# A change to a kernel

A Trainium2 kernel in raw Bass. Each change is traced through the code before it is run; then its result is given, and at the end why.

## The inputs

From the reference program:

~~~python
D_MODEL = 1024
BATCH = 1
SEQ = 256
DEPTH = 2
N_MIXERS = 2
N_A_LAYERS = (DEPTH + 1) // 2
N_B_LAYERS = DEPTH // 2
RMS_EPS = 1e-6
RWKV_HEAD = 64
RWKV_HEADS = D_MODEL // RWKV_HEAD
LORA_DECAY = 64
LORA_AAA = 64
LORA_GATE = 160
RWKV_GN_EPS = 64e-5
N_SHIFT = 6
RET_HEADS = 4
RET_QK = D_MODEL // RET_HEADS
RET_V = 2 * RET_QK
RET_CHUNK = 128
ROPE_BASE = 10000.0
D_FF = 2816
N_EXPERTS = 8
TOP_K = 2
D_FF_EXPERT = 3584
kernel_name = "hybrid_rwkv7_retnet_moe"
_drawn_inputs = setup_inputs
def setup_inputs(seed: int = 0) -> dict:
    key = jax.random.key(seed)
    ks = iter(jax.random.split(key, 48))
    D = D_MODEL
    NA, NB = N_A_LAYERS, N_B_LAYERS
    H, N = RWKV_HEADS, RWKV_HEAD
    def nrm(shape, scale):
        return jax.random.normal(next(ks), shape, jnp.float32) * scale
    def uni(shape, lo, hi):
        return jax.random.uniform(next(ks), shape, jnp.float32, lo, hi)
    inp = {}
    inp["x"] = nrm((BATCH, SEQ, D), 1.0)
    inp["norm_mix"] = 1.0 + nrm((DEPTH, D), 0.02)
    inp["norm_ffn"] = 1.0 + nrm((DEPTH, D), 0.02)
    inp["norm_final"] = 1.0 + nrm((D,), 0.02)
    inp["a_mu"] = uni((NA, N_SHIFT, D), 0.0, 1.0)
    inp["a_wr"] = nrm((NA, D, D), D ** -0.5)
    inp["a_wk"] = nrm((NA, D, D), D ** -0.5)
    inp["a_wv"] = nrm((NA, D, D), D ** -0.5)
    inp["a_wo"] = nrm((NA, D, D), D ** -0.5)
    inp["a_w0"] = uni((NA, D), -6.0, 1.0)
    inp["a_w1"] = nrm((NA, D, LORA_DECAY), D ** -0.5)
    inp["a_w2"] = nrm((NA, LORA_DECAY, D), 0.1 * LORA_DECAY ** -0.5)
    inp["a_a0"] = nrm((NA, D), 0.1)
    inp["a_a1"] = nrm((NA, D, LORA_AAA), D ** -0.5)
    inp["a_a2"] = nrm((NA, LORA_AAA, D), 0.1 * LORA_AAA ** -0.5)
    inp["a_g1"] = nrm((NA, D, LORA_GATE), D ** -0.5)
    inp["a_g2"] = nrm((NA, LORA_GATE, D), LORA_GATE ** -0.5)
    inp["a_kk"] = 0.85 + nrm((NA, D), 0.05)
    inp["a_ka"] = 1.0 + nrm((NA, D), 0.05)
    inp["a_rk"] = nrm((NA, H, N), 0.1)
    inp["a_gn_w"] = 1.0 + nrm((NA, D), 0.02)
    inp["a_gn_b"] = nrm((NA, D), 0.02)
    inp["b_wq"] = nrm((NB, D, RET_HEADS * RET_QK), D ** -0.5)
    inp["b_wk"] = nrm((NB, D, RET_HEADS * RET_QK), D ** -0.5)
    inp["b_wv"] = nrm((NB, D, RET_HEADS * RET_V), D ** -0.5)
    inp["b_wg"] = nrm((NB, D, RET_HEADS * RET_V), D ** -0.5)
    inp["b_wo"] = nrm((NB, RET_HEADS * RET_V, D), (RET_HEADS * RET_V) ** -0.5)
    inp["f_w1"] = nrm((NA, D, D_FF), D ** -0.5)
    inp["f_w3"] = nrm((NA, D, D_FF), D ** -0.5)
    inp["f_w2"] = nrm((NA, D_FF, D), D_FF ** -0.5)
    inp["m_router"] = nrm((NB, D, N_EXPERTS), D ** -0.5)
    inp["m_w1"] = nrm((NB, N_EXPERTS, D, D_FF_EXPERT), D ** -0.5)
    inp["m_w3"] = nrm((NB, N_EXPERTS, D, D_FF_EXPERT), D ** -0.5)
    inp["m_w2"] = nrm((NB, N_EXPERTS, D_FF_EXPERT, D), D_FF_EXPERT ** -0.5)
    return inp
def setup_inputs(seed=0):
    import zlib
    import numpy as np
    out = dict(_drawn_inputs(seed))
    spreads = {}
    factors = {'norm_final': 2.992, 'a_w1': 4.64, 'a_w2': 4.962}
    for name, (base, spread) in spreads.items():
        noise = np.random.default_rng([zlib.crc32(name.encode()), seed]).standard_normal(out[name].shape)
        drawn = base * np.exp(spread * noise) if base else spread * noise
        out[name] = __import__('jax').numpy.asarray(drawn.astype(out[name].dtype))
    for name, factor in factors.items():
        out[name] = (out[name] * factor).astype(out[name].dtype)
    return out
~~~

## The kernel

This version passes the check below. Parts that the changes do not touch are left out, as marked.

~~~python
import math
from contextlib import ExitStack
import numpy as np
import concourse.bass as bass
from concourse import mybir
F32 = mybir.dt.float32
F32R = mybir.dt.float32r
I32 = mybir.dt.int32
ALU = mybir.AluOpType
ACT = mybir.ActivationFunctionType
AX = mybir.AxisListType
P = 128
D = 1024
T = 256
KT = D // P
TT = T // P
EPS = 1e-6
GN_EPS = 64e-5
NH, HN = 16, 64
NP = NH // 2
CH = 64
NC = T // CH
LEVELS = 6
# ... lines 24 to 29 left out
SLOT = 4096
R_UNIT = 1024
R_RING = 8
R_UNITS = 3 * KT
UNIT = 2048
RING = 6
# ... lines 36 to 56 left out
Q_COLS = Q_LEV + (LEVELS - 1) * 64
def const_tables():
# ... lines 59 to 75 left out
    for lv in range(LEVELS):
        b = 2 << lv
        same = (r // b) == (k // b)
        low = same & (r % b >= b // 2) & (k % b < b // 2)
# ... lines 80 to 97 left out
def build(nc, x, consts, qconsts, tabs, params, rows, rstream, pstream, mstream, out):
    ctx = ExitStack()
    with ctx:
        def sb(name, cols, dt=F32):
            return ctx.enter_context(nc.sbuf_tensor(name, [P, cols], dt))
# ... lines 103 to 111 stand in the diff
        workr = sb("workr", WORK, F32R)
        h = sb("h", TT * D)
        cst = sb("cst", C_COLS)
        par = sb("par", P_COLS)
        small = sb("small", 256)
        route = sb("route", 384)
        itab = sb("itab", 16, I32)
        sent = nc.dram_tensor("sent", ((NI + 1) * P, D), F32, kind="Internal").ap()
# ... lines 120 to 128 stand in the diff
        def pair(i):
            n = i % (M_PAIRS if i >= PRE else PAIRS)
            base, at = (pairs_r, n * 2 * UNIT) if n < PAIRS else (workr, 12288 + (n - PAIRS) * 2 * UNIT)
            return base[:, at:at + UNIT], base[:, at + UNIT:at + 2 * UNIT]
        def vec(v, k):
            return par[:, v * KT + k:v * KT + k + 1]
# ... lines 135 to 150 stand in the diff
        BKh = blk(8, 2).rearrange("p (n c k) -> p n c k", n=NP, c=NC)
        UV = blk(12, 2).rearrange("p (c h v) -> p c h v", c=NC, h=NH)
        gtok = blk(14).rearrange("p (t d) -> p t d", t=TT)
        vtok_r = blk(15).rearrange("p (t d) -> p t d", t=TT)
        AR = blk(16, 2).rearrange("p (n c x t) -> p n c x t", n=NP, c=NC, x=2)
        ygT = fm(blk(16))
        Qm = [blk(n).rearrange("p (h t) -> p h t", h=NH) for n in (4, 5, 8, 9)]
# ... lines 158 to 160 left out
        for n in (6, 10):
            whole = blk(n, 2)
            part = [whole[:, i * 1024:(i + 1) * 1024] for i in range(4)]
# ... lines 164 to 176 stand in the diff
        lora2, gate2a, gate2b = (lora_sb[:, 768 + n * D:768 + (n + 1) * D] for n in range(3))
        wo2 = blk(6, 2)
        gC = small[:, 64:96]
# ... lines 180 to 221 left out
        nil = wk(24576, 512)
# ... lines 223 to 245 left out
        s_gm = sem("gained_residual_ready")
        s_rr = sem("routing_root_ready")
        s_dg = sem("root_diagonals_ready")
# ... lines 249 to 254 stand in the diff
        s_wo = [sem(f"rwkv_output_weights_{c}") for c in range(2)]
        s_wf = sem("rwkv_output_weights_used")
        s_u = sem("normed_tile_ready")
        s_dx = sem("token_difference_ready")
        s_pad = sem("normed_pad_zeroed")
        s_mx = [sem(f"mix_{n}_tile_ready") for n in "rwkvag"]
        s_kt = sem("key_tile_projected")
        s_rt = sem("receptance_tile_projected")
        s_rs = sem("scan_restarts_ready")
        s_gi = sem("inverse_cumulated_decay_ready")
        s_ge = sem("cumulated_decay_exponentiated")
        s_w = [sem(f"weights_{i}") for i in range(RING)]
# ... lines 267 to 279 left out
        s_pj = sem("projection_ready")
        s_pe = sem("projection_stored")
        s_kkr = sem("kk_raw_ready")
        s_sq = sem("kk_squared")
        s_pz = sem("pool_zeroed")
        s_g = sem("cumulated_decay_ready")
        s_BK = sem("BK_ready")
# ... lines 287 to 293 left out
        s_ja = sem("core_stored_by_scalar")
# ... lines 295 to 324 left out
        s_nil = sem("zero_tile_ready")
# ... lines 326 to 348 left out
        s_m1 = sem("moe_silu_ready")
        s_ma = sem("moe_act_ready")
        s_ye = sem("expert_output_stored")
# ... lines 352 to 360 stand in the diff
        jobs += [("Q", 1, 0)]
        jobs += [("W", 1, 1), ("Q", 1, 1), ("T", 1, 1), ("X", 0, 0), ("R", 1, 1),
                 ("W", 1, 2), ("U", 0, 0), ("T", 1, 2), ("S", 0, 0), ("R", 1, 2),
                 ("W", 1, 3), ("X", 1, 0), ("T", 1, 3), ("U", 1, 0), ("R", 1, 3),
                 ("W", 1, 4), ("S", 1, 0), ("T", 1, 4), ("Y", 0, 0), ("R", 1, 4),
                 ("W", 1, 5), ("Q", 2, 0), ("Q", 2, 1), ("R", 1, 5),
                 ("X", 2, 0), ("Q", 3, 0), ("U", 2, 0), ("Q", 3, 1), ("S", 2, 0),
# ... lines 368 to 371 left out
        slot_of = {j: last_slots[j] if j in last_slots else (n + 2) % 4 for n, j in enumerate(jobs)}
        before = {j: next((i for i in reversed(jobs[:n]) if slot_of[i] == slot_of[j]), None) for n, j in enumerate(jobs)}
        stores = {"V": "a", "B": "a", "T": "a", "R": "a", "Y": "a", "M": "d", "N": "d", "Z": "d", "Q": "d", "W": "d", "S": "d",
                  "X": "ad", "U": "ad", "G": "ad"}
        count = {}
# ... lines 377 to 382 stand in the diff
            return [(s_ja if who == "a" else s_jd, count[job, who]) for who in stores[job[0]]]
        def made(job):
            return s_job, number[job] + 1
        def jbank(job, half=None):
            s = 2 * slot_of[job]
            if half is None:
                return ps[:, s:s + 2, :].rearrange("p b n -> p (b n)")
            return ps[:, s + half, :]
# ... lines 391 to 423 left out
        def _(sp):
            for t in range(TT):
                sp.dma_start(hv[:, t, :], x[:, t, :]).then_inc(s_x[t], 16)
            for i in range(R_UNITS):
# ... lines 428 to 433 left out
                if 0 <= n < KT - 1:
                    sp.wait_ge(s_kt, n + 1)
                elif n == KT - 1:
                    sp.wait_ge(s_pj, J_K + 4)
                elif KT <= n < 2 * KT - 1:
                    sp.wait_ge(s_rt, n - KT + 1)
                elif n == 2 * KT - 1:
                    sp.wait_ge(s_pj, J_RB + 2)
                k, w = i % KT, (2, 4, 6)[i // KT]
                sp.dma_start(r_unit(i).rearrange("p (c n) -> p c n", c=2),
                             rstream[w:w + 2, :, k * 512:(k + 1) * 512].rearrange("c p n -> p c n")
                             ).then_inc(s_ra[i % R_RING], 16)
            for c in range(2):
                if c:
                    sp.wait_ge(*made(("U", 1, 0)))
                else:
                    sp.wait_ge(*made(("V", 7, 0)))
                sp.dma_start(wo2 if c else slot(0), rstream[8 + c]).then_inc(s_wo[c], 16)
            sp.wait_ge(s_ygT, 4)
            for i in (0, 1, 4, 5, 2, 3):
                if i == 2:
                    sp.wait_ge(s_acc, 3)
                sp.dma_start(unit(i), pstream[i]).then_inc(s_w[i % RING], 16)
            peeled = (PRE - RING) % RING
            for i in range(RING, RING + peeled):
                sp.wait_ge(s_lo, i - RING + 1)
                sp.dma_start(unit(i), pstream[i]).then_inc(s_w[i % RING], 16)
            with sp.Fori(0, (PRE - RING - peeled) // RING) as g:
                for j in range(RING):
                    i = RING + peeled + j
                    sp.wait_ge(s_lo, g * RING + (i - RING + 1))
                    sp.dma_start(unit(i), pstream[bass.ds(g * RING + i, 1), :, :].rearrange(
                        "a p n -> p (a n)")).then_inc(s_w[i % RING], 16)
            with sp.Fori(0, NE * E_UNITS // RING) as g:
                for j in range(RING):
                    i = PRE + j
                    sp.wait_ge(s_lo, g * RING + (i - RING + 1))
                    sp.dma_start(unit(i), mstream[bass.ds(g * RING + j, 1), :, :].rearrange(
                        "a p n -> p (a n)")).then_inc(s_w[i % RING], 16)
            sp.wait_ge(s_tabr, 1)
            extras = sp.value_load(itab[0:1, 0:1], min_val=0, max_val=EXTRA)
            for n in range(EXTRA):
                with sp.If(extras > n):
                    e = sp.value_load(itab[0:1, n + 1:n + 2], min_val=0, max_val=NE - 1)
                    base = PRE + (NE + n) * E_UNITS
                    with sp.Fori(0, E_UNITS // RING) as g:
                        for j in range(RING):
                            i = base + j
                            sp.wait_ge(s_lo, g * RING + (i - RING + 1))
                            sp.dma_start(unit(i), mstream[bass.ds(e * E_UNITS + g * RING + j, 1), :, :]
                                         .rearrange("a p n -> p (a n)")).then_inc(s_w[i % RING], 16)
# ... lines 485 to 491 left out
        def _(pool):
            chain = [0]
            def link(ins):
# ... lines 495 to 525 stand in the diff
                pool.wait_ge(s_uv, c + 1)
            for done in stored(("Z", 0, 0)):
                pool.wait_ge(*done)
            pool.wait_ge(s_uv, NC)
            v4 = vtok_r.rearrange("p t (h v) -> p (t h) v", h=NH)
            link(nc.gpsimd.tensor_tensor(v4, v4, bon.rearrange("p t h -> p (t h)").unsqueeze(2).to_broadcast(
                [P, TT * NH, HN]), ALU.mult))
            link(nc.gpsimd.tensor_tensor(vtok_r, vtok_r, gnb.unsqueeze(1).to_broadcast([P, TT, D]), ALU.add))
            nc.gpsimd.tensor_tensor(vtok_r, vtok_r, gtok, ALU.mult).then_inc(s_cb, 1)
            nc.gpsimd.tensor_tensor(gtok, gtok, gnw.unsqueeze(1).to_broadcast([P, TT, D]), ALU.mult).then_inc(s_cb, 1)
# ... lines 536 to 538 left out
            nc.gpsimd.tensor_tensor(y0, y0, gsum.unsqueeze(2).to_broadcast([P, NH, HN]), ALU.subtract).then_inc(s_gc0, 1)
# ... lines 540 to 544 left out
            nc.gpsimd.tensor_tensor(y0f, y0f, vtok_r[:, 0, :], ALU.add).then_inc(s_yg, 1)
# ... lines 546 to 570 left out
        def _(a):
# ... lines 572 to 575 left out
            def norm_squares():
# ... lines 577 to 580 left out
                act_f(sd[:, 0:2], rstd[:, 0:2], ACT.Sqrt).then_inc(s_sd, 1)
# ... lines 582 to 586 left out
            def root(n):
                a.wait_ge(s_ms, n + 1)
                act_f(sd[:, 2 * n:2 * n + 2], rstd[:, 2 * n:2 * n + 2], ACT.Sqrt).then_inc(s_sd, 1)
            def norm_high(n, v, c):
                a.wait_ge(s_nt, turns_for(n, c))
                for k in range(4 * c, 4 * c + 4):
                    act_f(uT2[n][:, k, 0, :], turned(n, k), ACT.Copy, scale=vec(v, k)).then_inc(s_uTa, 1)
            def split(i):
                a.wait_ge(s_w[i % RING], 16 * (i // RING + 1))
                if i >= PAIRS:
                    a.wait_ge(s_pu, i - PAIRS + 1)
                act_f(pair(i)[0], unit(i), ACT.Copy).then_inc(s_hi, 1)
            norm_squares()
            a.dma_start(qc, qconsts).then_inc(s_q, 16)
            a.dma_start(gnw, rows[0:1, :].to_broadcast([P, D])).then_inc(s_q, 16)
            a.dma_start(gnb, rows[1:2, :].to_broadcast([P, D])).then_inc(s_q, 16)
            def take(j):
                a.wait_ge(s_pj, j + 1)
# ... lines 605 to 624 stand in the diff
                for j, dst, v in ((J_WA + 2 * q, dT, V_W0), (J_WA + 2 * q + 1, aT, V_A0)):
                    b = take(j)
                    for i in range(2):
                        k = 2 * q + i
                        ins = act_f(fm(dst)[:, k, :], b[:, i * T:(i + 1) * T], ACT.Sigmoid, bias=vec(v, k))
                    ins.then_inc(s_pe, 1)
            a.wait_ge(s_g, 1)
            act_f(giT, gT, ACT.Exp, scale=math.exp(-0.5)).then_inc(s_gi, 1)
            a.wait_ge(s_gi, 1)
# ... lines 634 to 649 stand in the diff
                    elif kind in "TR":
                        act_f(sets[c][kind].rearrange("p c n s -> p (c n s)"), jbank(j), ACT.Copy).then_inc(s_ja, 1)
                    elif kind == "X":
                        act_f(Xst[0:64].rearrange("p n v -> p (n v)"), jbank(j, 0)[0:64, :], ACT.Copy).then_inc(s_ja, 1)
                    elif kind == "U":
                        act_f(UV[up:up + 64, c, 0::2, :], jbank(j, 0)[up:up + 64, :].rearrange("p (n v) -> p n v", n=NP),
                              ACT.Copy).then_inc(s_ja, 1)
                    elif kind == "Y":
                        act_f(yS[:, c].rearrange("p (n x) v -> p x n v", x=2),
                              jbank(j).rearrange("p (x n v) -> p x n v", x=2, n=NP), ACT.Copy).then_inc(s_ja, 1)
                    elif kind == "G":
                        act_f(ygT[:, 0:4, c * P:(c + 1) * P], jbank(j, 0).rearrange("p (k s) -> p k s", k=4),
                              ACT.Copy).then_inc(s_ygT, 1)
# ... lines 663 to 666 left out
                if number[j] == gn_root_after or j == ("Y", 1, 0):
                    a.wait_ge(s_gv, 1 if number[j] == gn_root_after else 2)
                    act_f(gsd, gvar, ACT.Sqrt).then_inc(s_gs, 1)
# ... lines 670 to 679 left out
            def ffn_high(f):
                a.wait_ge(s_fa, f + 1)
                act_f(hTh[:, f, :], a32[:, f % 2, :], ACT.Copy).then_inc(s_fah, 1)
            a.wait_ge(s_nil, 1)
            for f in range(FT):
# ... lines 685 to 687 left out
                act_f(low2[:, f % 2], hidden_banks(f)[:, :, T:2 * T], ACT.Copy).then_inc(s_fc, 1)
# ... lines 689 to 695 left out
                if f % 2 and f // 2 < FILLS:
                    for rows_, done in ((sent, s_zero), (back, s_yw)):
                        n = (NI + 1) * P // FILLS
                        a.dma_start(rows_[f // 2 * n:(f // 2 + 1) * n, :].rearrange("(p i) (b d) -> p (i b) d", p=P, b=2),
                                    nil.unsqueeze(1).to_broadcast([P, 2 * n // P, 512])).then_inc(done, 16)
# ... lines 701 to 716 left out
            for j in rjobs:
                kind, i, who = j
                bank = ps[:, rnum[j[:2]] % 8, :]
                if kind == "o":
# ... lines 721 to 726 left out
                    if i % 4 == 3:
                        a.wait_ge(s_om, i // 4 + 1)
                        act_f(rsd[:, i - 3:i + 1], rss[:, i - 3:i + 1], ACT.Sqrt).then_inc(s_or, 1)
                elif kind in "vg":
# ... lines 731 to 736 left out
                    act_f(dst[:, i % 2, (i // 2) * 512:(i // 2 + 1) * 512], bank,
                          ACT.Copy if kind == "v" else ACT.Silu, scale=sd[:, 4 + i % 2:5 + i % 2]).then_inc(s_rA, 1)
# ... lines 739 to 828 left out
            for c in range(2):
                a.wait_ge(s_lo6, c + 1)
                act_f(yh[:, c * 512:(c + 1) * 512], ps[:, 4 + c, :], ACT.Copy).then_inc(s_yh, 1)
# ... lines 832 to 838 left out
            act_f(sd[:, 8:10], rstd[:, 8:10], ACT.Sqrt).then_inc(s_sd, 1)
        @block.vector
        def _(v):
            chain = [0]
            V = nc.vector
            def link(ins):
                chain[0] += 1
                ins.then_inc(d_step, 1)
                v.wait_ge(d_step, chain[0])
# ... lines 848 to 853 left out
            def norm_low(n, vn, c):
                for k in range(4 * c, 4 * c + 4):
                    v.wait_ge(s_uTa, 8 * (n - 1) + 2 * (k // 2) + 2)
                    V.scalar_tensor_tensor(out=uT2[n][:, k, 1, :], in0=turned(n, k), scalar=vec(vn, k),
                                           in1=uT2[n][:, k, 0, :].bitcast(F32), op0=ALU.mult,
                                           op1=ALU.subtract).then_inc(s_uTd, 1)
# ... lines 860 to 879 left out
            def split(i):
                v.wait_ge(s_hi, i + 1)
                V.tensor_tensor(pair(i)[1], unit(i), pair(i)[0].bitcast(F32), ALU.subtract).then_inc(s_lo, 1)
# ... lines 883 to 890 left out
            def normed(k):
                if k % 2 == 0:
                    v.wait_ge(s_nt, k // 2 + 1)
                V.scalar_tensor_tensor(out=uP[:, k, 1:T + 1], in0=ps[:, 4 + k // 2, (k % 2) * T:(k % 2 + 1) * T],
                                       scalar=vec(V_NM0, k), in1=rrow0, op0=ALU.mult, op1=ALU.mult).then_inc(s_u, 1)
            def difference(k):
                v.wait_ge(s_u, k + 1)
                V.tensor_tensor(dxT[:, k, :], uP[:, k, 0:T], uP[:, k, 1:T + 1], ALU.subtract).then_inc(s_dx, 1)
            def mixed(n, k):
# ... lines 900 to 909 stand in the diff
            for n in (MG, MR, MV):
                for k in range(KT):
                    mixed(n, k)
            v.wait_ge(s_pe, J_K + 4)
# ... lines 914 to 919 stand in the diff
            link(V.tensor_tensor(kkT, kkT, sqT, ALU.mult))
            v.wait_ge(s_pe, J_WA + 7)
# ... lines 922 to 927 stand in the diff
            link(V.scalar_tensor_tensor(out=kmT, in0=kmT, scalar=1.0, in1=kT, op0=ALU.add, op1=ALU.mult))
# ... lines 929 to 934 stand in the diff
                                    ALU.mult).then_inc(s_BK, 1)
            c3 = lambda z: z.rearrange("p (c t) -> p c t", t=CH)
            A3 = AR.rearrange("p n c x t -> p (n c) x t")
            v.wait_ge(s_ge, 1)
            V.tensor_copy(gC.unsqueeze(2), gT.rearrange("p (c t) -> p c t", t=CH)[:, :, CH - 1:CH])
            v.wait_ge(s_pe, J_G + 4)
            V.scalar_tensor_tensor(out=A3[:, :, 0, 1:CH], in0=c3(kkT)[:, :, 1:CH], scalar=-1.0,
                                   in1=c3(gT)[:, :, 0:CH - 1], op0=ALU.mult, op1=ALU.mult).then_inc(s_AR, 1)
            V.tensor_scalar(A3[:, :, 0, 0:1], c3(kkT)[:, :, 0:1], -1.0, None, ALU.mult).then_inc(s_AR, 1)
            v.wait_ge(s_pe, J_RB + 2)
            V.tensor_tensor(A3[:, :, 1, :], c3(rT), c3(gT), ALU.mult).then_inc(s_AR, 1)
# ... lines 946 to 952 left out
            def group_norm(t, step):
# ... lines 954 to 957 left out
                if step == 0:
                    for done in stored(("Y", t, 0)):
                        v.wait_ge(*done)
# ... lines 961 to 977 left out
                else:
                    V.tensor_tensor(yf, yf, vtok_r[:, t, :], ALU.add).then_inc(s_yg, 1)
            def first_group_norm(step):
                y = yS[:, 0]
                if step == 0:
                    for done in stored(("Y", 0, 0)):
                        v.wait_ge(*done)
# ... lines 985 to 996 left out
            for j in jobs:
                kind, c, n = j
                if "d" in stores[kind] and kind != "S":
                    v.wait_ge(*made(j))
                if kind == "Z":
                    V.tensor_copy(bon.rearrange("p t h -> p (t h)"), jbank(j)[:, 0:32]).then_inc(s_jd, 1)
# ... lines 1003 to 1006 left out
                elif kind in "MN":
# ... lines 1008 to 1010 left out
                    else:
                        V.tensor_tensor(s["Rf"], b3, wide(Q_UP0, 16), ALU.mult)
                        V.tensor_tensor(s["Mf"], b3, wide(Q_MU, 16), ALU.mult).then_inc(s_jd, 1)
                        if c == 0:
                            v.wait_ge(s_jd, count[j, "d"])
# ... lines 1016 to 1020 left out
                elif kind == "X":
                    V.tensor_copy(Xst[64:128].rearrange("p n v -> p (n v)"), jbank(j, 1)[64:128, :]).then_inc(s_jd, 1)
# ... lines 1023 to 1321 left out
            for c in range(2):
                cs = slice(c * 512, (c + 1) * 512)
                v.wait_ge(s_yh, c + 1)
                V.tensor_tensor(yl[:, cs], ps[:, 4 + c, :], yh[:, cs].bitcast(F32), ALU.subtract).then_inc(s_ylo, 1)
# ... lines 1326 to 1345 left out
        def _(pe):
            owed = []
            def M(*args, **kw):
                ins = nc.tensor.matmul(*args, **kw)
                if owed:
                    ins.then_inc(owed.pop(), 1)
                return ins
# ... lines 1353 to 1378 left out
            def M3(dst, left, right, start, stop, **kw):
                M(dst, left[0], right[0], start=start, stop=False, **kw)
                M(dst, left[0], right[1], start=False, stop=False, **kw)
                return M(dst, left[1], right[0], start=False, stop=stop, **kw)
# ... lines 1383 to 1390 left out
                return ps[:, j % 8, :]
            def arrived(i):
                pe.wait_ge(s_ra[i % R_RING], 16 * (i // R_RING + 1))
# ... lines 1394 to 1404 stand in the diff
                    ins.then_inc(s_kt, 1)
            pe.wait_ge(s_u, KT)
            pe.wait_ge(s_l1, 16)
            l1 = lora1.rearrange("p (k n) -> p k n", k=KT)
            b = job(J_T1)
            for k in range(KT):
                for m, n in enumerate((MW, MA)):
                    pe.wait_ge(s_mx[n], k + 1)
                    ins = M(b[64 * m:64 * m + 64, 0:T], l1[:, k, 64 * m:64 * m + 64], mix[n][:, k, :],
                            start=(k == 0), stop=(k == KT - 1))
            ins.then_inc(s_pj, 1)
            for m in range(2):
                b = job(J_G1 + m)
                for k in range(KT):
                    pe.wait_ge(s_mx[MG], k + 1)
                    ins = M(b[0:32 if m else P, 0:T], l1[:, k, 128 + P * m:256 + 32 * m], mix[MG][:, k, :], start=(k == 0),
                            stop=(k == KT - 1))
                ins.then_inc(s_pj, 1)
            pe.wait_ge(s_sq, 1)
            pe.wait_ge(s_q, 48)
            for n in range(4):
                M(job(J_SS + n), qc[:, Q_BO:Q_BO + P], sqT[:, n * 512:(n + 1) * 512], start=True,
# ... lines 1427 to 1439 stand in the diff
                        ins.then_inc(s_rt, 1)
            receptance(0, J_RA)
            pe.wait_ge(s_l2, 16)
            pe.wait_ge(s_pe, J_T1 + 1)
            for q in range(4):
                pair_of = [job(J_WA + 2 * q + m) for m in range(2)]
                for i in range(2):
                    k = 2 * q + i
                    for m in range(2):
                        r = slice(64 * m, 64 * m + 64)
                        ins = M(pair_of[m][:, i * T:(i + 1) * T], lora2[r, k * P:(k + 1) * P], lor[r, :], start=True, stop=True)
                        if i:
                            ins.then_inc(s_pj, 1)
# ... lines 1453 to 1455 left out
            banks = [job(J_G + q) for q in range(4)]
# ... lines 1457 to 1459 left out
            for q in range(4):
                t, n, r = q % 2, q // 2, slice(32 * q, 32 * q + 32)
                M(banks[q], sg2[r, t * P:(t + 1) * P], gate2b[r, n * 512:(n + 1) * 512], start=False,
                  stop=True).then_inc(s_pj, 1)
# ... lines 1464 to 1473 left out
            def wait_stored(job):
                for done in stored(job):
                    pe.wait_ge(*done)
# ... lines 1477 to 1499 left out
            for j in jobs:
# ... lines 1501 to 1506 left out
                    mixer_output(2)
                if number[j] < 4:
                    pe.wait_ge(s_pe, (J_WA + 8, J_RB + 2, J_G + 3, J_G + 4)[number[j]])
# ... lines 1510 to 1521 stand in the diff
                    for i in range(2):
                        for x_ in range(NC - 1):
                            ins = nc.tensor.transpose(jbank(j, i)[:, x_ * P:(x_ + 1) * P], BKh[:, 2 * c + i, x_, :], ident)
                elif kind == "Z":
                    pe.wait_ge(s_z, 1)
                    for t in range(TT):
                        for p_ in range(NP):
# ... lines 1529 to 1539 left out
                elif kind in "MN":
                    if j == ("M", 0, 0):
                        pe.wait_ge(s_BK, 4)
# ... lines 1543 to 1558 left out
                elif kind == "X":
                    wait_stored(("Q", c, 0))
                    wait_stored(("Q", c, 1))
# ... lines 1562 to 1590 left out
                elif kind == "Y":
# ... lines 1592 to 1594 left out
                    for hd in range(NH):
                        p_ = hd // 2
                        for i in range(2):
                            o = slice(64 * i, 64 * i + 64)
                            ins = M(jbank(j, hd % 2)[o, p_ * 64:(p_ + 1) * 64], Qm[2 * c + i][:, place(hd), 64:128],
                                    UV[:, 2 * c + i, hd, :], start=(p_ == 0 and c == 0 and i == 0), stop=True,
                                    skip_group_check=True)
# ... lines 1602 to 1616 left out
            for f in range(FT):
# ... lines 1618 to 1623 left out
                for i, k in order:
# ... lines 1625 to 1633 left out
                    ins = M(bank[:, 0:T], w[1][:, k, i, :], uT2[1][:, k, 0, :], start=False, stop=(k == KT - 1),
                            skip_group_check=True)
# ... lines 1636 to 1776 left out
            def router(t, c):
                for k in range(4 * c, 4 * c + 4):
                    ins = M(ps[:, 3, 8 * t:8 * t + 8], uT3[:, k, t * P:(t + 1) * P],
                            par[:, P_ROUTER + 8 * k:P_ROUTER + 8 * k + 8], start=(k == 0 and t == 0), stop=(k == KT - 1),
                            skip_group_check=True)
# ... lines 1782 to 1905 left out
def kernel(**inputs):
# ... lines 1907 to 1909 left out
    def cols(w, n=512):
# ... lines 1911 to 1954 left out
~~~

## The check

Each version is built for the chip and then run in the instruction-level simulator with its race detector on. The run must end, and the outputs must be finite and agree with the reference within bounds. A version can fail by a data race, a semaphore race, a deadlock, NaN or inf, wrong values, a read of memory that it has not written, or a refusal by the build. The simulator fills memory that was never written with NaN and refuses most reads of bytes that still belong to an earlier tile.

## Change 1, to the kernel above

~~~diff
--- before.py
+++ after.py
@@ -103,9 +103,11 @@
         def sem(name):
             return ctx.enter_context(nc.semaphore(name))
         PAIR_COLS, WORK = PAIRS * 2 * UNIT, 25088
-        with nc.sbuf_tensor("mem", [P, RING * UNIT + PAIR_COLS + WORK], F32) as mem:
+        with nc.sbuf_tensor("ring_r", [P, RING * UNIT], F32R) as ring_r:
             pass
         ring = sb("ring", RING * UNIT)
+        with nc.sbuf_tensor("pairs", [P, PAIR_COLS], F32) as pairs:
+            pass
         pairs_r = sb("pairs_r", PAIR_COLS, F32R)
         with nc.sbuf_tensor("work", [P, WORK], F32) as work:
             pass
@@ -120,9 +122,9 @@
         back = nc.dram_tensor("back", ((NI + 1) * P, D), F32, kind="Internal").ap()
         ps = ctx.enter_context(nc.psum_tensor("ps", [P, 8, 512], F32))
         def slot(p):
-            return mem[:, p * SLOT:(p + 1) * SLOT]
+            return ring[:, p * SLOT:(p + 1) * SLOT]
         def r_unit(i):
-            return mem[:, i % R_RING * R_UNIT:(i % R_RING + 1) * R_UNIT]
+            return ring[:, i % R_RING * R_UNIT:(i % R_RING + 1) * R_UNIT]
         def unit(i):
             p = (i + FIRST) % RING
             return ring[:, p * UNIT:(p + 1) * UNIT]
@@ -135,16 +137,29 @@
         hv = h[:, :].rearrange("p (t d) -> p t d", t=TT)
         ident = cst[:, C_ID:C_ID + P]
         ones = cst[:, C_ONE:C_ONE + P]
+        def region(low, high, n, count):
+            assert n + count <= 6 or n >= 6
+            return low[:, n * 2048:(n + count) * 2048] if n < 6 else high[:, (n - 6) * 2048:(n + count - 6) * 2048]
         def blk(n, count=1):
-            return mem[:, 3 * SLOT + n * 2048:3 * SLOT + (n + count) * 2048]
+            return region(pairs, work, n, count)
+        def blk_r(n, count=1):
+            return region(pairs_r, workr, n, count)
         def fm(a):
             return a.rearrange("p (k t) -> p k t", k=KT)
-        uP = mem[:, 3 * SLOT:3 * SLOT + KT * (T + 1)].rearrange("p (k t) -> p k t", k=KT)
+        uP = pairs[:, 0:KT * (T + 1)].rearrange("p (k t) -> p k t", k=KT)
         dxT = fm(blk(8))
         MR, MW, MK, MV, MA, MG = range(6)
         mix = [fm(blk(n)) for n in (3, 13, 12, 2, 10, 11)]
         kT, rT, aT = blk(4), blk(5), blk(6)
-        dT, restart, gT, giT = blk(7), blk(13), blk(11), blk(7)
+        dT, restart, gT, giT = blk(7), blk(10), blk(11), blk(7)
+        mixK_hi, mixR_hi, mixV_hi = fm(blk_r(9)), fm(blk_r(12)), fm(blk_r(13))
+        mixK_lo, mixR_lo, mixV_lo = fm(blk_r(12)), fm(blk_r(3)), fm(blk_r(2))
+        wV_hi = [fm(blk_r(n)) for n in (3, 4)]
+        ring8, ring8_lo = (z[:, 0:R_RING * R_UNIT].rearrange("p (k n) -> p k n", k=KT) for z in (ring, ring_r))
+        def wK_hi(k):
+            return blk_r(4 + k // 4 * 2, 2)[:, k % 4 * R_UNIT:(k % 4 + 1) * R_UNIT]
+        def wR_hi(half, k):
+            return blk_r(0 if half else 6, 2)[:, k * 512:(k + 1) * 512]
         sqT, kkT, kmT = blk(8), blk(9), blk(10)
         BK = blk(0, 2).rearrange("p (n c x t) -> p n c x t", n=NP, c=NC, x=2)
         BKT = blk(2, 2).rearrange("p (n c k) -> p n c k", n=NP, c=NC)
@@ -164,13 +179,13 @@
             full = {k: z.rearrange("p (c n s) -> p c n s", c=2, n=NP) for k, z in zip("TRMW", part)}
             flat = {k + "f": z.rearrange("p (x s) -> p x s", s=64) for k, z in zip("TRMW", part)}
             sets.append(dict(full, **flat, seeds=whole[:, 0:3072].rearrange("p (x s) -> p x s", s=64)))
-        qc = mem[:, 2 * SLOT:2 * SLOT + Q_COLS]
-        gnw = mem[:, 2 * SLOT + 1280:2 * SLOT + 2304]
-        gnb = mem[:, 2 * SLOT + 2304:2 * SLOT + 3328]
-        Xst = mem[:, 2 * SLOT + 3328:2 * SLOT + 3840].rearrange("p (n v) -> p n v", n=NP)
+        qc = ring[:, 2 * SLOT:2 * SLOT + Q_COLS]
+        gnw = ring[:, 2 * SLOT + 1280:2 * SLOT + 2304]
+        gnb = ring[:, 2 * SLOT + 2304:2 * SLOT + 3328]
+        Xst = ring[:, 2 * SLOT + 3328:2 * SLOT + 3840].rearrange("p (n v) -> p n v", n=NP)
         assert Q_COLS <= 1280
-        yS = mem[:, SLOT:SLOT + 2048].rearrange("p (t h v) -> p t h v", t=TT, h=NH)
-        St = [mem[:, SLOT + 2048 + 512 * i:SLOT + 2560 + 512 * i].rearrange("p (n v) -> p n v", n=NP) for i in range(4)]
+        yS = ring[:, SLOT:SLOT + 2048].rearrange("p (t h v) -> p t h v", t=TT, h=NH)
+        St = [ring[:, SLOT + 2048 + 512 * i:SLOT + 2560 + 512 * i].rearrange("p (n v) -> p n v", n=NP) for i in range(4)]
         lora_sb = blk(16, 2)
         lor, sg1, sg2 = (lora_sb[:, n * T:(n + 1) * T] for n in range(3))
         lora1 = blk(14, 2)[:, 0:KT * 288]
@@ -249,6 +264,18 @@
         s_rb = sem("root_row_ready")
         s_fr = sem("ffn_hidden_scaled")
         s_ra = [sem(f"rwkv_weights_{i}") for i in range(R_RING)]
+        s_kh = sem("key_weight_high_parts_ready")
+        s_kl = sem("key_weight_low_parts_ready")
+        s_mkh = sem("key_mix_high_parts_ready")
+        s_mkl = sem("key_mix_low_parts_ready")
+        s_rh = sem("receptance_weight_high_parts_ready")
+        s_rl = sem("receptance_weight_low_parts_ready")
+        s_mrh = sem("receptance_mix_high_parts_ready")
+        s_mrl = sem("receptance_mix_low_parts_ready")
+        s_vh = sem("value_weight_high_parts_ready")
+        s_vl = sem("value_weight_low_parts_ready")
+        s_mvh = sem("value_mix_high_parts_ready")
+        s_mvl = sem("value_mix_low_parts_ready")
         s_l1 = sem("lora_first_loaded")
         s_l2 = sem("lora_second_loaded")
         s_l3 = sem("gate_second_loaded")
@@ -352,9 +379,8 @@
         s_fin = sem("final_ready")
         s_out = sem("output_written")
         J_K, J_T1, J_G1, J_SS, J_RA, J_WA, J_RB, J_G, J_END = 0, 4, 5, 7, 11, 13, 21, 23, 27
-        jobs = [("V", 0, 0), ("V", 1, 0), ("M", 0, 0), ("N", 0, 0), ("V", 2, 0), ("V", 3, 0)]
-        fill = {1: [("V", 4, 0)], 2: [("M", 1, 0), ("V", 5, 0)], 3: [("N", 1, 0), ("V", 6, 0)],
-                4: [("V", 7, 0), ("Z", 0, 0), ("Q", 0, 0)],
+        jobs = [("V", i, 0) for i in range(5)] + [("M", 0, 0), ("N", 0, 0), ("V", 5, 0), ("V", 6, 0)]
+        fill = {1: [("V", 7, 0)], 2: [("M", 1, 0)], 3: [("N", 1, 0)], 4: [("Z", 0, 0), ("Q", 0, 0)],
                 5: [("B", 0, 0), ("B", 1, 0), ("B", 2, 0), ("B", 3, 0), ("Q", 0, 1)]}
         for lv in range(1, LEVELS):
             jobs += [("W", 0, lv)] + fill[lv] + [("T", 0, lv)] * (lv < LEVELS - 1) + [("R", 0, lv)]
@@ -377,6 +403,8 @@
         for who in "ad":
             mine = [j for j in jobs if who in stores[j[0]] and j[0] != "G"]
             count.update({(j, who): n + 1 for n, j in enumerate(mine)})
+        def v_part(i):
+            return i % 2, i // 2
         def stored(job):
             if job[0] == "G":
                 return [(s_ygT, 2 * job[1] + 2)]
@@ -495,31 +523,47 @@
                 chain[0] += 1
                 ins.then_inc(p_step, 1)
                 pool.wait_ge(p_step, chain[0])
-            nc.gpsimd.memset(nil, 0.0).then_inc(s_nil, 1)
+            def low(out_, weights, high, counted):
+                nc.gpsimd.tensor_tensor(out_, weights, high.bitcast(F32), ALU.subtract).then_inc(counted, 1)
             nc.gpsimd.memset(uP[:, :, 0:1], 0.0).then_inc(s_pad, 1)
-            pool.wait_ge(s_pj, J_T1 + 1)
-            link(nc.gpsimd.memset(restart, 1.0))
-            nc.gpsimd.memset(restart.rearrange("p (c t) -> p c t", t=CH)[:, :, 0:1], 0.0).then_inc(s_rs, 1)
-            pool.wait_ge(s_g, 1)
-            nc.gpsimd.memset(blk(12, 2), 0.0).then_inc(s_pz, 1)
+            for k in range(KT):
+                pool.wait_ge(s_kh, k + 1)
+                low(ring8_lo[:, k, :], ring8[:, k, :], wK_hi(k), s_kl)
+            for half in range(2):
+                for k in range(KT):
+                    pool.wait_ge(s_rh, KT * half + k + 1)
+                    low(ring8_lo[:, k, half * 512:half * 512 + 512], ring8[:, k, half * 512:half * 512 + 512], wR_hi(half, k), s_rl)
+                if half == 0:
+                    pool.wait_ge(s_pj, J_T1 + 1)
+                    link(nc.gpsimd.memset(restart, 1.0))
+                    nc.gpsimd.memset(restart.rearrange("p (c t) -> p c t", t=CH)[:, :, 0:1], 0.0).then_inc(s_rs, 1)
+                    nc.gpsimd.memset(nil, 0.0).then_inc(s_nil, 1)
+            for k in range(KT):
+                pool.wait_ge(s_vh, k + 1)
+                low(ring8_lo[:, k, 0:T], ring8[:, k, 0:T], wV_hi[0][:, k, :], s_vl)
+            for m in range(1, 4):
+                pool.wait_ge(s_vh, KT + m)
+                low(ring8_lo[:, :, m * T:(m + 1) * T], ring8[:, :, m * T:(m + 1) * T], wV_hi[m % 2], s_vl)
+            pool.wait_ge(s_pj, J_RB + 2)
+            nc.gpsimd.memset(blk(12), 0.0).then_inc(s_pz, 1)
             pool.wait_ge(s_BK, 4)
             pool.wait_ge(s_AR, 2)
             nc.gpsimd.tensor_tensor(BKh[:, :, 0:NC - 1, :], BK.rearrange("p n c x t -> p n c (x t)")[:, :, 0:NC - 1, :],
                                     gC.rearrange("p (n c) -> p n c", c=NC)[:, :, 0:NC - 1].unsqueeze(3).to_broadcast(
                                         [P, NP, NC - 1, P]), ALU.mult).then_inc(s_BKh, 1)
-            pool.wait_ge(s_pz, 1)
             for c in range(NC):
                 if c % 2 == 0:
-                    for m in range(4):
-                        for done in stored(("V", 2 * c + m, 0)):
-                            pool.wait_ge(*done)
+                    for done in stored(("V", 6 + c // 2, 0)):
+                        pool.wait_ge(*done)
                 if c == 2:
+                    nc.gpsimd.memset(blk(13), 0.0).then_inc(s_pz, 1)
                     for done in stored(("N", 1, 0)):
                         pool.wait_ge(*done)
                     pool.wait_ge(s_q, 48)
                     seeds, eye = sets[1]["seeds"], qc[:, Q_EYE:Q_EYE + 64]
                     nc.gpsimd.tensor_tensor(seeds, seeds, eye.unsqueeze(1).to_broadcast([P, 48, 64]),
                                             ALU.add).then_inc(s_seed[1], 1)
+                pool.wait_ge(s_pz, 1 + c // 2)
                 r0 = 64 * (c % 2)
                 nc.gpsimd.tensor_copy(UV[r0:r0 + 64, c], vtok_r[r0:r0 + 64, c // 2, :].rearrange(
                     "p (h v) -> p h v", h=NH)).then_inc(s_uv, 1)
@@ -605,20 +649,53 @@
                 return ps[:, j % 8, :]
             def store(j, dst, q, function=ACT.Copy):
                 act_f(dst[:, q * 512:(q + 1) * 512], take(j), function).then_inc(s_pe, 1)
+            def key_high(k):
+                a.wait_ge(s_ra[k], 16)
+                act_f(wK_hi(k), r_unit(k), ACT.Copy).then_inc(s_kh, 1)
+            def receptance_high(half, k):
+                a.wait_ge(s_ra[k], 32)
+                if not half:
+                    if k < 6:
+                        a.wait_ge(s_kt, 5 + k // 2)
+                    else:
+                        a.wait_ge(s_pj, J_K + 4)
+                act_f(wR_hi(half, k), r_unit(k)[:, half * 512:half * 512 + 512], ACT.Copy).then_inc(s_rh, 1)
+            key_high(0)
+            key_high(1)
+            for k in range(KT):
+                a.wait_ge(s_mx[MK], k + 1)
+                act_f(mixK_hi[:, k, :], mix[MK][:, k, :], ACT.Copy).then_inc(s_mkh, 1)
+                if k + 2 < KT:
+                    key_high(k + 2)
+            for k in range(4):
+                receptance_high(0, k)
             for q in range(4):
                 store(J_K + q, kT, q)
+            a.preload_act_table(ACT.Sigmoid)
+            a.wait_ge(s_mx[MR], KT)
+            act_f(mixR_hi, mix[MR], ACT.Copy).then_inc(s_mrh, 1)
             b = take(J_T1)
             act_f(lor[0:64, :], b[0:64, 0:T], ACT.Tanh)
             act_f(lor[64:128, :], b[64:128, 0:T], ACT.Copy).then_inc(s_pe, 1)
+            receptance_high(0, 4)
+            receptance_high(0, 5)
             a.wait_ge(s_kkr, 1)
             act_f(sqT, kkT, ACT.Square).then_inc(s_sq, 1)
+            receptance_high(0, 6)
+            receptance_high(0, 7)
             act_f(sg1, take(J_G1)[:, 0:T], ACT.Sigmoid).then_inc(s_pe, 1)
             b = take(J_G1 + 1)
             for r in range(4):
                 ins = act_f(sg2[32 * r:32 * r + 32, :], b[0:32, 0:T], ACT.Sigmoid)
             ins.then_inc(s_pe, 1)
+            a.preload_act_table(ACT.Sqrt)
+            a.wait_ge(s_mx[MV], KT)
+            act_f(mixV_hi, mix[MV], ACT.Copy).then_inc(s_mvh, 1)
             for q in range(4):
                 store(J_SS + q, sqT, q, ACT.Sqrt)
+            for k in range(KT):
+                receptance_high(1, k)
+            a.preload_act_table(ACT.Sigmoid)
             for q in range(2):
                 store(J_RA + q, rT, q)
             for q in range(4):
@@ -634,16 +711,29 @@
             act_f(gT, gT, ACT.Exp, scale=-math.exp(-0.5)).then_inc(s_ge, 1)
             for q in range(2):
                 store(J_RB + q, rT, 2 + q)
+            def value_high(m):
+                if m % 2:
+                    a.wait_ge(s_BK, 1)
+                if m >= 2:
+                    a.wait_ge(*made(("V", 2 * m - 3, 0)))
+                act_f(wV_hi[m % 2], ring8[:, :, m * T:(m + 1) * T], ACT.Copy).then_inc(s_vh, 1)
+            for k in range(KT):
+                a.wait_ge(s_ra[k], 48)
+                act_f(wV_hi[0][:, k, :], ring8[:, k, 0:T], ACT.Copy).then_inc(s_vh, 1)
             for q in range(4):
                 b = take(J_G + q)
                 act_f(gtok[:, q % 2, (q // 2) * 512:(q // 2 + 1) * 512], b, ACT.Copy).then_inc(s_pe, 1)
+            value_high(1)
             for j in jobs:
                 kind, c, n = j
                 up = 64 * (1 - c % 2)
+                if j in (("V", 2, 0), ("V", 4, 0)):
+                    value_high(2 if c == 2 else 3)
                 if "a" in stores[kind]:
                     a.wait_ge(*made(j))
                     if kind == "V":
-                        act_f(vtok_r[:, c // 4, c % 4 * T:(c % 4 + 1) * T], jbank(j, 0)[:, 0:T], ACT.Copy).then_inc(s_ja, 1)
+                        t, m = v_part(c)
+                        act_f(vtok_r[:, t, m * T:(m + 1) * T], jbank(j, 0)[:, 0:T], ACT.Copy).then_inc(s_ja, 1)
                     elif kind == "B":
                         act_f(BKT[:, 2 * c:2 * c + 2, 0:NC - 1, :].rearrange("p n c k -> p n (c k)"),
                               jbank(j).rearrange("p (n s) -> p n s", n=2)[:, :, 0:(NC - 1) * P], ACT.Copy).then_inc(s_ja, 1)
@@ -900,10 +990,16 @@
                 v.wait_ge(s_dx, k + 1)
                 V.scalar_tensor_tensor(out=mix[n][:, k, :], in0=dxT[:, k, :], scalar=vec(V_MU + n, k),
                                        in1=uP[:, k, 1:T + 1], op0=ALU.mult, op1=ALU.add).then_inc(s_mx[n], 1)
+            def key_low(k):
+                v.wait_ge(s_mkh, k + 1)
+                V.tensor_tensor(mixK_lo[:, k, :], mix[MK][:, k, :], mixK_hi[:, k, :].bitcast(F32), ALU.subtract).then_inc(s_mkl, 1)
             for k in range(KT):
                 normed(k)
+                if k:
+                    key_low(k - 1)
                 difference(k)
                 mixed(MK, k)
+            key_low(KT - 1)
             for k in range(KT):
                 mixed(MW, k)
                 mixed(MA, k)
@@ -914,6 +1010,10 @@
             for k in range(KT):
                 ins = V.tensor_scalar(fm(kkT)[:, k, :], fm(kT)[:, k, :], vec(V_KK, k), None, ALU.mult)
             ins.then_inc(s_kkr, 1)
+            v.wait_ge(s_mrh, 1)
+            V.tensor_tensor(mixR_lo, mix[MR], mixR_hi.bitcast(F32), ALU.subtract).then_inc(s_mrl, 1)
+            v.wait_ge(s_mvh, 1)
+            V.tensor_tensor(mixV_lo, mix[MV], mixV_hi.bitcast(F32), ALU.subtract).then_inc(s_mvl, 1)
             v.wait_ge(s_pe, J_SS + 4)
             link(V.tensor_scalar(sqT, sqT, 1e-12, None, ALU.max))
             link(V.reciprocal(sqT, sqT))
@@ -922,6 +1022,7 @@
             v.wait_ge(s_rs, 1)
             V.tensor_tensor_scan(gT, restart, dT, 0.0, ALU.mult, ALU.add).then_inc(s_g, 1)
             v.wait_ge(s_pe, J_WA + 8)
+            v.wait_ge(s_g, 1)
             for k in range(KT):
                 ins = V.tensor_scalar(fm(kmT)[:, k, :], fm(aT)[:, k, :], 1.0, vec(V_KA, k), ALU.subtract, ALU.mult)
             link(ins)
@@ -929,6 +1030,7 @@
             link(V.tensor_tensor(aT, kkT, aT, ALU.mult))
             c4 = lambda z: z.rearrange("p (n c t) -> p n c t", n=NP, c=NC)
             v.wait_ge(s_gi, 1)
+            v.wait_ge(s_pj, J_RB + 2)
             for o in range(2):
                 for pos, src in ((o, kmT), (1 - o, aT)):
                     V.tensor_tensor(BK[:, :, o::2, pos, :], c4(src)[:, :, o::2, :], c4(giT)[:, :, o::2, :],
@@ -1394,11 +1496,14 @@
                 return r_unit(i)
             banks = [job(J_K + q) for q in range(4)]
             for k in range(KT):
-                w = arrived(k)
-                pe.wait_ge(s_mx[MK], k + 1)
+                pe.wait_ge(s_kl, k + 1)
+                pe.wait_ge(s_mkl, k + 1)
                 for f in range(KT):
-                    ins = M(banks[f // 2][:, (f % 2) * T:(f % 2 + 1) * T], w[:, f * P:(f + 1) * P], mix[MK][:, k, :],
-                            start=(k == 0 and f % 2 == 0), stop=(k == KT - 1), skip_group_check=True)
+                    cols = slice(f * P, (f + 1) * P)
+                    ins = M3(banks[f // 2][:, (f % 2) * T:(f % 2 + 1) * T],
+                             (wK_hi(k)[:, cols], ring8_lo[:, k, cols]),
+                             (mixK_hi[:, k, :], mixK_lo[:, k, :]),
+                             start=(k == 0 and f % 2 == 0), stop=(k == KT - 1), skip_group_check=True)
                     if k == KT - 1 and f % 2:
                         ins.then_inc(s_pj, 1)
                 if k < KT - 1:
@@ -1427,13 +1532,15 @@
                   stop=True).then_inc(s_pj, 1)
             def receptance(half, first):
                 banks = [job(first + i) for i in range(2)]
+                pe.wait_ge(s_mrl, 1)
                 for k in range(KT):
-                    w = arrived(R_RING + k)
-                    pe.wait_ge(s_mx[MR], k + 1)
+                    pe.wait_ge(s_rl, KT * half + k + 1)
                     for i in range(4):
-                        f = 4 * half + i
-                        ins = M(banks[i // 2][:, (i % 2) * T:(i % 2 + 1) * T], w[:, f * P:(f + 1) * P], mix[MR][:, k, :],
-                                start=(k == 0 and i % 2 == 0), stop=(k == KT - 1), skip_group_check=True)
+                        cols = slice(i * P, (i + 1) * P)
+                        ins = M3(banks[i // 2][:, (i % 2) * T:(i % 2 + 1) * T],
+                                 (wR_hi(half, k)[:, cols], ring8_lo[:, k, half * 512:half * 512 + 512][:, cols]),
+                                 (mixR_hi[:, k, :], mixR_lo[:, k, :]),
+                                 start=(k == 0 and i % 2 == 0), stop=(k == KT - 1), skip_group_check=True)
                         if k == KT - 1 and i % 2:
                             ins.then_inc(s_pj, 1)
                     if half and k < KT - 1:
@@ -1510,12 +1617,14 @@
                 if kind != "Y":
                     slot_free(j)
                 if kind == "V":
-                    t, m = c // 4, c % 4
+                    t, m = v_part(c)
+                    pe.wait_ge(s_mvl, 1)
                     for k in range(KT):
-                        w = arrived(2 * R_RING + k)
-                        pe.wait_ge(s_mx[MV], k + 1)
-                        ins = M(jbank(j, 0)[:, 0:T], mix[MV][:, k, t * P:(t + 1) * P], w[:, m * T:(m + 1) * T],
-                                start=(k == 0), stop=(k == KT - 1))
+                        pe.wait_ge(s_vl, KT + m if m else k + 1)
+                        tokens = slice(t * P, (t + 1) * P)
+                        ins = M3(jbank(j, 0)[:, 0:T], (mixV_hi[:, k, tokens], mixV_lo[:, k, tokens]),
+                                 (wV_hi[m % 2][:, k, :], ring8_lo[:, k, m * T:(m + 1) * T]),
+                                 start=(k == 0), stop=(k == KT - 1))
                 elif kind == "B":
                     if c == 0:
                         pe.wait_ge(s_BKh, 1)
~~~

### Trace

1. Hunks in order.
- `mem` is replaced by aliased names `ring_r`/`ring`, `pairs`/`pairs_r`, `work`/`workr`; `slot`, `r_unit`, `qc`, `gnw`, `gnb`, `Xst`, `yS`, `St` move to `ring`.
- `region`, `blk_r`, and high/low views for K, R, V are added; `restart` moves from block 13 to 10.
- Twelve semaphores are added.
- V jobs are reordered and `v_part` is added.
- Pool: low parts, later `restart` and `nil`, split `s_pz`.
- ACT: high parts, table preloads, `value_high`.
- DVE: `key_low`, `mixR_lo`, `mixV_lo`, waits on `s_g` and `J_RB + 2`.
- PE: `M3` for K, R and V.

2. Aliasing. `ring_r` leaves its context before `ring` is allocated, as `mem` did. The ring is 6·2048 = 12288 columns = 3·SLOT, so the old block base holds. Blocks 0–5 need 12288 columns of `pairs`, which agrees with `workr` starting extra pairs after `PAIRS`. Blocks 16,2 end at work column 24576, where `nil` starts. All printed calls satisfy the assert in `region`. No space is added.

3. Key high parts. `wK_hi(k)` for k=0..3 lies in blocks 4–5, for 4..7 in 6–7. ACT copies after `s_ra[k]` ≥ 16; Pool waits `s_kh` k+1 and subtracts in place into `ring8_lo[:, k, :]`; PE waits `s_kl` and `s_mkl`. Is the ring reloaded too early? SP's refill n waits `s_kt` n+1, and PE's matmuls for k=n follow Pool's and ACT's reads. Closed at n=7 by `J_K + 4`.

4. `mixK_hi` is block 9 and `mixK_lo` is block 12 in place. DVE runs normed(1), key_low(0), difference(1), mixed(1); key_low(0) needs `s_mkh` 1, which needs `s_mx[MK]` 1, already issued. The last is key_low(7) after mixed(7). No cycle arises, since ACT's `key_high(k+2)` waits only a DMA.

5. Does `receptance_high(0, k)` overwrite weights still in use? `wR_hi(0,0)` and `(0,1)` cover `wK_hi(4)`; the wait is `s_kt` ≥ 5, which k=4 raises. k=2,3 cover `wK_hi(5)` and wait for 6; k=4,5 cover `wK_hi(6)` and wait for 7; k=6,7 cover `wK_hi(7)` and wait for `J_K + 4`. Exact in each case. The store of `kT` into block 4 covers only `wK_hi(0)` and `(1)`, long read when `s_pj` reaches 1.

6. `mixR_hi` (block 12) overwrites `mixK_lo`. ACT reaches it after all four `J_K` stores, so the key matmuls are complete. `mixR_lo` overwrites `mix[MR]` after `s_mrh`. `mixV_hi` (block 13) overwrites `mix[MW]`, whose reader `J_T1` was taken earlier on ACT. `wR_hi(1, k)` covers blocks 0–1, where `uP` lives; ACT has already waited `s_mx[MV]` ≥ 8, the last reader of `uP`. Those are clean.

7. Is there a loop among Pool, ACT, DVE and PE? Pool half 0 needs `s_rh` 8; ACT issues k=4,5 after `take(J_T1)` and k=6,7 after `s_kkr`. `J_T1` needs MW and MA mixes; `s_kkr` needs `s_pe` 4. DVE then waits `s_mrh`, already past on ACT, and `s_mvh`, which follows `J_G1` takes that need MG mixes done before. PE's receptance needs `s_mrl` and `s_rl`; both follow. `J_RA` reuses banks 3 and 4, stored by then. Nothing waits backwards.

8. `restart` in block 10 overwrites `mix[MA]` after `s_pj` 5, when `J_T1` has read it. `kmT` then overwrites `restart`; the added `v.wait_ge(s_g, 1)` orders that behind the scan. `BK` in blocks 0–1 replaces `wR_hi(1)`; DVE waits `J_RB + 2`.

9. V weights. `wV_hi[0]` is block 3 over `mixR_lo`; ACT has taken `J_RB` before. `wV_hi[1]` is block 4 over `kT`; `s_BK` ≥ 1 follows the linked operation that reads `kT`. m=2 rewrites block 3 after `made(("V", 1, 0))`; m=3 rewrites block 4 after V3. With `v_part`, V0,V1 are m=0 and V2,V3 are m=1, so both are right. PE waits `s_vl` k+1 for m=0, then 9, 10, 11; Pool's counts are 8 plus one per m. ACT reads columns m·T before Pool alters them. V4 needs value_high(3)? No: V4 is m=2, already issued before V2's store. ACT at V4 needs only V3 made. No deadlock.

10. Bank slots. The job count stays 14 before level 5, so later slots do not shift. V0..V3 take slots 2, 3, 0, 1, each in its first bank: 4, 6, 0, 2. The waits `J_WA+8`, `J_RB+2`, `J_G+3`, `J_G+4` cover jobs 20, 22, 24 and 26. M is number 5, slot 3, banks 6 and 7; bank 7 held `J_G`, stored before V3 began. N is number 6, slot 0, banks 0 and 1, also free.

11. Accumulation. In K and R, `start` is set only at k=0 for the even half of a bank. The Trainium skill's PSUM page says `first_mm` clears the bits of the whole bank over the written quadrants, so the odd half's first product overwrites and the next two add. V has one group per bank. Operands of each `M3` are all F32R.

12. UV. Chunks 0–1 are block 12, chunks 2–3 block 13. Pool clears block 12 after `J_RB + 2`, when `mixR_hi` is dead. Block 13 is cleared at c=2 after V7 is stored, so `mixV_hi` has no reader left. V6 is the last t=0 tile, V7 the last t=1; `s_pz` 1 and 2 precede the copies. The GPSIMD page warns that Pool order is no barrier between cores; these use the same partitions per core, and the wait is present.

13. Later reuse. `Qm[0]` (block 4) and `BKT` (blocks 2–3) are stored for jobs after V7 on PE, whose completion is in program order by the TensorE page. `slot(0)` is refilled after V7. The placement of `rrow0` and the norm scratch is left out and cannot be judged, nor can the total of semaphores.

14. Forecast. No printed access is unordered. The riskiest is `wV_hi[1]` over `kT`, closed by `a.wait_ge(s_BK, 1)`. The remaining doubt lies in unseen lines and in the builder's acceptance of `preload_act_table` and F32R outputs on Pool. A pass is expected.

Verdict before the run: it passes the check (chance of passing: 84 in 100).

### Result

The version passed the check. It also gave the right result on a Trainium2 chip.

## Why change 1 passed

A near version failed with a data race:

~~~text
RaceCondition: Single-core race (core 0)
WRITE(work) without proper synchronization with prior op READ(work) which is DVE instruction #95, but this WRITE is only synchronized with DVE instructions through #94.
Prior Instruction I-2321 : DVE TensorScalarPtr wait:S[scan_restarts_ready]>=1 out=[dt.float32@work_set+10240:[[25088, 128], [1, 2048]]] in=[dt.float32@work_set+8192:[[25088, 128], [1, 2048]], 0, dt.float32@work_set+2048:[[25088, 128], [1, 2048]]] op0=AluOpType.mult reverse0=False op1=AluOpType.add reverse1=False apply_transpose=False is_tensor_scalar_addr=False is_scalar_tensor_tensor=True is_tensor_tensor_scan=True negate_second_output=False  update:S[cumulated_decay_ready]++1
[cut]
~~~

From that version to this one:

~~~diff
--- before.py
+++ after.py
@@ -1023,4 +1023,5 @@
             V.tensor_tensor_scan(gT, restart, dT, 0.0, ALU.mult, ALU.add).then_inc(s_g, 1)
             v.wait_ge(s_pe, J_WA + 8)
+            v.wait_ge(s_g, 1)
             for k in range(KT):
                 ins = V.tensor_scalar(fm(kmT)[:, k, :], fm(aT)[:, k, :], 1.0, vec(V_KA, k), ALU.subtract, ALU.mult)
~~~

The tightest place is block 10. This change sets `dT, restart, gT, giT = blk(7), blk(10), blk(11), blk(7)`, and `kmT` is also block 10. In the earlier kernel `restart` was block 13, so the scan and the `kmT` loop shared no bytes there.

The scan reads `restart`, then the vector engine soon overwrites block 10 with `V.tensor_scalar(fm(kmT)[:, k, :], ...)`. Nothing else printed makes that write wait for the scan: `v.wait_ge(s_pe, J_WA + 8)` counts ScalarE stores only. The added `v.wait_ge(s_g, 1)` waits on the scan's own `.then_inc(s_g, 1)`.

The near version lacks only that line. Its message names the prior read: the scan, reading `work_set+8192`, which is (10 − 6)·2048, the start of block 10; its output at 10240 is block 11 and its input at 2048 is block 7. The unsynchronised write is likely the first `kmT` slice; the cut message does not show it. The deciding rule is the message's: vector instruction #95 needs its own synchronisation, and the write was ordered only through #94. The Trainium skill's VectorE page also says that the pipeline drain does not make a same-engine read-after-write safe; for a later write over a read it gives no such measurement. What the near version would do on a chip: not run.

The trace in hindsight. The forecast was right, and step 8 decided it: it names `kmT` overwriting `restart` and the added `s_g` wait, the one line whose absence failed the near version.

Step 12 is false in "these use the same partitions per core". For odd `c`, `r0` is 64, so the copy counts its cores from partition 64: core 0 takes 64–79, which core 4 cleared in the full-height memset. The `s_pz` wait does order that pair.

Step 10 miscounts in "The job count stays 14 before level 5": 14 leaves out the W, T and R jobs. The count is 26 in both versions, 6 + 12 + 8 before and 9 + 12 + 5 now, so its conclusion that later slots do not shift still holds.

Step 2 leans on `PAIRS`, which is left out; step 13 leaves `rrow0` and the norm scratch unjudged. The result settles the doubts of step 14: `preload_act_table` and F32R outputs on Pool were accepted, and the unseen lines did no harm.

To carry over. When a change moves a buffer onto a block that a later instruction of the same engine overwrites, as on the vector engine here, find the wait or explicit drain that shows the last reader complete; waits on other engines' counters do not order that pair unless those engines had themselves waited, directly or through others, for the reader's completion.
